# A change to a kernel

A Trainium2 kernel in raw Bass. Each change is traced through the code before it is run; then its result is given, and at the end why.

## The inputs

From the reference program:

~~~python
D_MODEL = 2048
BATCH = 1
SEQ = 256
DEPTH = 1
MLA_HEADS = 8
QK_NOPE = 128
QK_ROPE = 64
V_HEAD = 128
Q_LORA = 512
KV_LORA = 512
ROPE_THETA = 10000.0
SWA_Q_HEADS = 16
SWA_KV_HEADS = 2
SWA_GROUP = SWA_Q_HEADS // SWA_KV_HEADS
SWA_HEAD_DIM = 64
WINDOW = 128
BLOCK = 128
REL_BUCKETS = 32
REL_MAX_DIST = 128
MLP_HIDDEN = 4 * D_MODEL
EPS = 1e-6
MLA_WIDTH = MLA_HEADS * V_HEAD
SWA_WIDTH = SWA_Q_HEADS * SWA_HEAD_DIM
MIX_WIDTH = MLA_WIDTH + SWA_WIDTH
SWA_KV_WIDTH = SWA_KV_HEADS * SWA_HEAD_DIM
IN_WIDTH = Q_LORA + KV_LORA + QK_ROPE + SWA_WIDTH + 2 * SWA_KV_WIDTH
IN_SPLIT_POINTS = (
    Q_LORA,
    Q_LORA + KV_LORA,
    Q_LORA + KV_LORA + QK_ROPE,
    Q_LORA + KV_LORA + QK_ROPE + SWA_WIDTH,
    Q_LORA + KV_LORA + QK_ROPE + SWA_WIDTH + SWA_KV_WIDTH,
)
SGU_WIDTH = D_MODEL // 2
SGU_CHUNK = 128
SGU_GROUPS = 8
SGU_GROUP_DIM = SGU_WIDTH // SGU_GROUPS
HY_WIDTH = D_MODEL // 2
HY_ORDER = 2
HY_SHORT = 3
HY_EMB = 33
HY_BANDS = (HY_EMB - 1) // 2
def setup_inputs(seed=0):
    out = dict(first_inputs(seed))
    for name, value in second_inputs(seed + 1).items():
        if name != "x":
            out[name + "_2"] = value
    return out
def setup_inputs(seed=0):
    import zlib
    import numpy as np
    out = dict(_drawn_inputs(seed))
    spreads = {}
    factors = {'attn_norm': 3.325,
     'q_a_norm': 8.0,
     'kv_a_norm': 6.016,
     'sinks': 8.0,
     'b_ada_2': 8.0,
     'b_in_2': 8.0,
     'sgu_ln_g_2': 192.368,
     'sgu_ln_b_2': 200.0,
     'sgu_b_2': 200.0,
     'hy_conv_w_2': 2.876,
     'hy_conv_b_2': 8.0,
     'hy_w1_2': 7.767,
     'hy_b1_2': 8.0,
     'hy_w2_2': 6.526,
     'hy_b2_2': 8.0,
     'hy_freq_2': 8.0,
     'hy_w3_2': 5.813,
     'hy_skip_2': 2.994,
     'w_branch_b_2': 2.927,
     'b_o_2': 200.0,
     'ln1_b_2': 2.831,
     'b_m1_2': 8.0,
     'b_m2_2': 8.0,
     'ln2_b_2': 2.749,
     'sgu_w_2': 3.071}
    for name, (base, spread) in spreads.items():
        noise = np.random.default_rng([zlib.crc32(name.encode()), seed]).standard_normal(out[name].shape)
        drawn = base * np.exp(spread * noise) if base else spread * noise
        out[name] = __import__('jax').numpy.asarray(drawn.astype(out[name].dtype))
    for name, factor in factors.items():
        out[name] = (out[name] * factor).astype(out[name].dtype)
    return out
~~~

## The kernel

This version passes the check below. Parts that the changes do not touch are left out, as marked.

~~~python
import math
from contextlib import ExitStack
import concourse.bass as bass
import numpy as np
from concourse import mybir
F32 = mybir.dt.float32
F32R = mybir.dt.float32r
I32 = mybir.dt.int32
BF16 = mybir.dt.bfloat16
ALU = mybir.AluOpType
ACT = mybir.ActivationFunctionType
AX = mybir.AxisListType
P = 128
D = 2048
S = 256
NB = S // P
DC = D // P
Q_LORA = 512
KV_LORA = 512
# ... lines 20 to 23 left out
SWH = 16
SWD = 64
NPAIR = SWH // 2
# ... lines 27 to 31 left out
ALPHA = 2.0 ** 0.25
# ... lines 33 to 35 left out
TILE = 2048
RING = 5
HIGH = 3
T_IN, T_KR, T_QB, T_KVB, T_WOUT = 0, 18, 19, 22, 26
T_MLP1 = 42
T_Z = 170
T_BA, T_BB, T_WO, T_MLP2 = 242, 250, 258, 274
SWA_0, MLA_0 = 9, T_WOUT
LAST = (T_Z - 1, T_MLP2 - 1, 401)
FIRST = (T_Z, T_MLP2)
# ... lines 46 to 57 left out
U_IN, U_QB, U_KVB, U_WOUT, U_MLP1, U_Z = 0, 10, 16, 22, 30, 78
U_BA, U_BB, U_WO, U_MLP2, U_END = 114, 122, 130, 134, 182
# ... lines 60 to 66 stand in the diff
COND_STEPS = (*COND_STEPS, *(T_MLP2 + QT + UPT + 2 * i for i in range(N_ADA - len(COND_STEPS))))
EARLY = len(COND_MLP1) + len(COND_Z)
assert len(COND_STEPS) == N_ADA and EARLY + len(COND_LATE) == 80
WOUT_ORDER = [(n, k) for n in range(4) for k in range(2)] + [(0, 2), (1, 2), (0, 3), (1, 3), (2, 2), (2, 3), (3, 2), (3, 3)]
def stream_order():
    order, a = [("w", w) for w in range(T_MLP1 + 2)], 0
# ... lines 73 to 79 left out
ORDER = stream_order()
WHERE = {what: n for n, what in enumerate(ORDER)}
# ... lines 82 to 91 stand in the diff
    if w == T_KR:
        return "narrow", U_IN + 9, 0
    if w < T_QB:
        return "cross", U_IN + w // 2, 8 * (w % 2)
    if w < T_KVB:
        return "pair", U_QB + 2 * (w - T_QB), 0
    if w < T_KVB + 2:
        return "tok", U_KVB + w - T_KVB, 0
    if w < T_WOUT:
        return "pair", U_KVB + 2 * (w - T_KVB) - 2, 0
    if w < T_MLP1:
        n, kq = WOUT_ORDER[w - T_WOUT]
        return "tok", U_WOUT + n + (4 if kq >= 2 else 0), 4 * kq
    if T_Z <= w < T_BA:
        l = (0, 2, 1, 3)[w - T_Z] if w < T_Z + 4 else w - T_Z
        return "cross", U_Z + l // 2, 8 * (l % 2)
    if T_BA <= w < T_BB:
        return "whole", U_BA + w - T_BA, 0
    if T_BB <= w < T_WO:
        return "half", U_BA + w - T_BA, 0
    if T_WO <= w < T_MLP2:
        return "tok", U_WO + (w - T_WO) // 4, 4 * ((w - T_WO) % 4)
    t0, u0 = (T_MLP1, U_MLP1) if w < T_Z else (T_MLP2, U_MLP2)
    q, l = divmod(w - t0, QT)
    if w < t0 + 4:
        l = (0, 2, 1, 3)[l]
    if l < UPT:
        return "up", u0 + QU * q + l // 2, 8 * (l % 2)
    return "tok", u0 + QU * q + UPU + (l - UPT) // 4, 4 * (l % 4)
def begins(w):
    kind, u, k0 = job(w)
    return kind in ("whole", "half", "pair", "narrow") or k0 == 0 or T_WOUT <= w < T_MLP1 and k0 == 8
def ends(w):
    kind, u, k0 = job(w)
# ... lines 126 to 128 left out
        return k0 in (4, 12)
# ... lines 130 to 160 left out
def _program(nc, dram, out, ctx):
    names = {}
    def sem(name):
        if name not in names:
            names[name] = ctx.enter_context(nc.semaphore(name))
        return names[name]
    A0 = -(-nc.sbuf_base // 64) * 64
    ctx.enter_context(nc.sbuf_tensor("arena", [P, 53200], F32))
    def at(name, shape, dt, off):
        return nc.alloc_sbuf_tensor_at(name, shape, dt, offset=A0 + off)
    K = 1024
# ... lines 172 to 178 stand in the diff
    H = 112 * K
    hs = at("hs", [P, DC, 2 * S], F32R, H)
# ... lines 181 to 249 left out
    g1_row = at("g1_row", [P, D], F32, Z + 16 * K)
    g2_row = at("g2_row", [P, D], F32, Z + 16 * K)
    f_sum = at("f_sum", [P, NB, D], F32, Z + 24 * K)
    fn_row = at("fn_row", [P, D], F32, Z + 32 * K)
    bo_row = at("bo_row", [P, D], F32, Z + 24 * K)
# ... lines 255 to 272 left out
    mixs = at("mixs", [P, DC, 2 * S], F32R, H)
# ... lines 274 to 307 left out
    def f(ap):
        return ap.bitcast(F32)
    loaded = [sem(f"weights_loaded_{i}") for i in range(RING)]
    hi_ready, lo_ready = sem("hi_ready"), sem("lo_ready")
    tile_done = sem("tile_done")
    cross_ready, squared, act_hi = sem("cross_ready"), sem("squared"), sem("act_hi")
    psum_free = [sem(f"psum_free_{i}") for i in range(2)]
# ... lines 315 to 321 stand in the diff
    def summed(e, u, w):
        if T_QB <= w < T_KVB and u % 2 == 0:
            e.wait_ge(sem("half_done"), w - T_QB + 1)
        elif T_KVB + 2 <= w < T_WOUT and u % 2 == 0:
            e.wait_ge(sem("half_done"), w - T_QB - 1)
# ... lines 327 to 333 stand in the diff
        bank = turned_bank(4 + 2 * (n % 2))
        return bank if t is None else bank[:, :, t * P:t * P + P]
    def part_turned(p):
        return turned_part[:, p] if p < 4 else turned[:, p - 4]
    def part_xs(p, half):
        n, t = PARTS[p]
        a = half * S + (0 if t is None else t * P)
        return xs[:, 4 * n:4 * n + 4, a:a + (S if t is None else P)]
# ... lines 342 to 347 left out
    def block(n):
        return slice(512 * n, 512 * n + 512)
    blk = ctx.enter_context(nc.Block())
    @blk.sync
    def _(sp):
# ... lines 353 to 364 left out
        for t in range(NB):
            sp.dma_start(resid[:, t, :], dram["x"][:, t, :]).then_inc(sem("tokens_loaded"), 16)
        load(4)
        for n in range(RING, len(ORDER)):
            kind, k = ORDER[n - RING]
            if kind == "w":
                sp.wait_ge(tile_done, k + 1)
# ... lines 372 to 380 left out
    def _(pool):
# ... lines 382 to 415 left out
        pool.wait_ge(tile_done, T_Z)
        pool.dma_start(sgw[:], dram["sgw"]).then_inc(sem("sgu_loaded"), 16)
        pool.dma_start(sgb[:], dram["sgb"]).then_inc(sem("sgu_loaded"), 16)
        pool.wait_ge(sem("seam_turned"), since("f", "turned") + 6)
        pool.dma_start(parked, resid[:]).then_inc(sem("resid_moved"), 16)
# ... lines 421 to 434 left out
        pool.dma_start(resid[:], parked).then_inc(sem("resid_moved"), 16)
        pool.wait_ge(sem("resid_moved"), 32)
        pool.wait_ge(sem("conv_out"), 4)
        pool.dma_start(bo_row[:], dram["bo_row"]).then_inc(sem("rows_loaded"), 16)
        pool.wait_ge(sem("rows_loaded"), 16)
        pool.dma_start(fn_row[:], dram["fn_row"]).then_inc(sem("rows_loaded"), 16)
# ... lines 441 to 445 left out
        pool.dma_start(g1_row[:], gates[0:1].rearrange("a c p -> a (c p)").broadcast_to([P, D])).then_inc(
            sem("gate_loaded"), 16)
        pool.wait_ge(sem("gate_loaded"), 16)
        pool.wait_ge(evac_done, U_WO)
        pool.dma_start(bm_row[:], dram["bm_row"]).then_inc(sem("bm_loaded"), 16)
# ... lines 451 to 457 stand in the diff
        pool.wait_ge(sem("gate_stored"), 32)
        pool.dma_start(g2_row[:], gates[1:2].rearrange("a c p -> a (c p)").broadcast_to([P, D])).then_inc(
            sem("gate_loaded"), 16)
    @blk.tensor
    def _(pe):
        def weights_moved(w, rhs, k0, nj, u, off, first, last, ready):
            for j in range(nj):
# ... lines 465 to 467 left out
                for c in range(2):
                    a = off + (j * 2 + c) * P
                    o2 = acc(u)[:, c]
                    hi, lo = high(w)[:, a:a + P], w_lo[:, place(w) % RING, a:a + P]
# ... lines 472 to 475 left out
        def narrow(w, rhs, u):
            for k in range(DC):
                o2 = acc(u)[0:ROPE, 0]
                a = slice(k * ROPE, k * ROPE + ROPE)
                hi, lo = high(w)[:, a], w_lo[:, place(w) % RING, a]
# ... lines 481 to 484 left out
        def both_halves(w, rhs, k0, nj, u, first, last, ready, hook):
            for j in range(nj):
# ... lines 487 to 493 left out
                hi = [high(w)[:, (j * 2 + c) * P:(j * 2 + c) * P + P] for c in range(2)]
                lo = [w_lo[:, place(w) % RING, (j * 2 + c) * P:(j * 2 + c) * P + P] for c in range(2)]
# ... lines 496 to 498 left out
                for c in range(2):
                    mm = pe.matmul(out[c], hi[c], rhs[:, k, :], start=(first and j == 0), stop=end)
                if not end:
                    for c in range(2):
                        mm = pe.matmul(out[c][:, S:2 * S], lo[c], rhs[:, k, 0:S], start=False, stop=False)
            return mm
# ... lines 505 to 516 stand in the diff
                        o2 = ps[:, 2 * (u % 2) + t, :]
                        x_hi, x_lo = rhs[:, k, t * P:t * P + P], rhs[:, k, S + t * P:S + t * P + P]
                        pe.matmul(o2, x_hi, hi, start=False, stop=False)
                        pe.matmul(o2, x_lo, hi, start=False, stop=False)
                        mm = pe.matmul(o2, x_hi, lo, start=False, stop=(v == w and j == 3))
                    if t == 1:
                        mm.then_inc(tile_done, 1)
                if t == 0:
                    mm.then_inc(sem("half_done"), 1)
        def first_tiles(name, w):
            lo = since(name, "lo")
            pair = (w, w + 1)
            def high_part(v, k, t):
                u = job(v)[1]
                x = xs[:, k, :].rearrange("p (h t s) -> p h t s", h=2, t=2)[:, :, t, :]
                for c in range(2):
# ... lines 533 to 555 stand in the diff
                    for c in range(2):
                        a = (k * 2 + c) * P
                        mm = pe.matmul(ps[:, 2 * (u % 2) + c, S:2 * S], w_lo[:, place(v) % RING, a:a + P], xs[:, k, 0:S],
                                       start=False, stop=False)
                mm.then_inc(tile_done, 1)
        def turn_part(name, p):
            n, t = PARTS[p]
            if p in (0, 2):
                pe.wait_ge(sem("seam_normed"), since(name, "normed") + p // 2 + 1)
            else:
                pe.wait_ge(sem("seam_scaled"), since(name, "scaled") + {1: 1, 3: 2, 4: 3, 5: 4}[p])
            turn_block(n, 4 + 2 * (n % 2), range(NB) if t is None else (t,)).then_inc(sem("seam_turned"), 1)
        def tokens_moved(w, rhs, k0, u, first, last):
            for j in range(4):
                k = k0 + j
                a = j * 512
                hi, lo = high(w)[:, a:a + 512], w_lo[:, place(w) % RING, a:a + 512]
# ... lines 573 to 579 left out
        def tile(w, rhs, ready=None, hook=None):
            kind, u, k0 = job(w)
            first = begins(w)
            pe.wait_ge(lo_ready, w + 1)
            if first and u >= 2:
                pe.wait_ge(psum_free[u % 2], u // 2)
            if kind == "pair":
                weights_moved(w, rhs, 0, 4, u, 0, True, True, ready).then_inc(sem("half_done"), 1)
                if hook is not None:
                    hook()
                if u + 1 >= 2:
                    pe.wait_ge(psum_free[(u + 1) % 2], (u + 1) // 2)
                mm = weights_moved(w, rhs, 0, 4, u + 1, 1024, True, True, ready)
            elif kind == "tok":
                if ready is not None:
                    pe.wait_ge(*ready(k0 // 4))
                mm = tokens_moved(w, rhs, k0, u, first, ends(w))
            elif kind == "narrow":
                mm = narrow(w, rhs, u)
            elif kind in ("up", "cross", "whole"):
                mm = both_halves(w, rhs, k0, 8, u, first, ends(w), ready, hook)
            else:
                if hook is not None:
                    weights_moved(w, rhs, k0, 4, u, 0, first, False, ready)
                    hook()
                    mm = weights_moved(w, rhs, k0 + 4, 4, u, 1024, False, ends(w), ready)
                else:
                    mm = weights_moved(w, rhs, k0, 8, u, 0, first, ends(w), ready)
            mm.then_inc(tile_done, 1)
        def stats(src, n, first, last, bank=4):
# ... lines 610 to 813 left out
                    mm.then_inc(sem("spectrum_made"), 1)
# ... lines 815 to 824 stand in the diff
                    tile(w, xs, rhs_ready if w < t0 + 4 else None)
                    if after is not None and w == t0:
                        after()
                elif l < UPT + 4:
                    tile(w, hs, lambda g: (evac_done, u0 + QU * q + 2 * (g + 1)))
                else:
                    tile(w, hs)
                if t0 == T_MLP1:
                    filter_work(w - T_MLP1)
                if w == T_MLP2 + 2 * QT + 20:
                    pe.wait_ge(sem("gate_column"), 1)
                    turn_gate(80).then_inc(sem("gate_turned"), 1)
        def turn_out(n, t):
            if n < 2:
                pe.wait_ge(sem("seam_normed"), since("ln2", "normed") + 2 * t + n + 1)
            else:
                pe.wait_ge(sem("seam_scaled"), since("ln2", "scaled") + 2 * t + n - 1)
            if n == 3 and t == 0:
                pe.wait_ge(psum_free[(U_END - 1) % 2], (U_END - 1) // 2 + 1)
            mm = turn_block(n, (4, 6, 0, 2)[n], (t,))
            if t == 1:
                mm.then_inc(sem("seam_turned"), 1)
        mlp(T_MLP1, U_MLP1, lambda h: (sem("m_lo"), h // 2 + 1), after=lambda: m_turn(3))
# ... lines 848 to 871 left out
        def back(i):
            pe.wait_ge(sem("y_made"), i + 1)
            for c in range(4):
                for j in range(2):
                    for m in range(2):
# ... lines 877 to 886 stand in the diff
                stats(sq[:, 1], 1, True, True, bank=4 + j).then_inc(sem("v_summed"), 1)
# ... lines 888 to 919 left out
                turn_gate(32).then_inc(sem("gate_turned"), 1)
# ... lines 921 to 932 stand in the diff
    @blk.scalar
    def _(act):
# ... lines 935 to 943 stand in the diff
            m = columns_of(w)
            act.activation(high(w)[:, 0:m], stage[:, n % RING, 0:m], ACT.Copy).then_inc(hi_ready, 1)
# ... lines 946 to 952 left out
        def square_last(t):
            act.wait_ge(*((evac_done, U_Z) if t else (sem("first_half_added"), 1)))
            act.wait_ge(sem("block_squared"), 7 + t)
            act.activation(junk[:, t], resid[:, t, block(3)], ACT.Square, accum_out=sums[:, t, 3:4]).then_inc(
# ... lines 957 to 962 left out
        def token_root(a=slice(0, NB)):
            roots[1] += 1
            act.wait_ge(sem("token_var_ready"), roots[1])
            act.activation(root_[:, a], var[:, a], ACT.Sqrt).then_inc(sem("token_root_ready"), 1)
# ... lines 967 to 973 stand in the diff
                ins = act.activation(part_turned(p)[:, i], part_bank(p)[:, i], ACT.Identity,
                                     bias=mod[:, sh + k:sh + k + 1], scale=mod[:, sc + k:sc + k + 1])
# ... lines 976 to 983 stand in the diff
            if name == "f":
                return act.activation(a, a, ACT.Copy, scale=r_tok[:, t:t + 1])
            return act.activation(a, a, ACT.Identity, bias=rt[:, t:t + 1], scale=r_tok[:, t:t + 1])
        def into_stage(name, sh, sc, w):
            if name == "f":
                square_last(0)
            token_root(slice(0, 1))
# ... lines 991 to 1000 stand in the diff
            scale_part(name, 2, 1).then_inc(sem("seam_scaled"), 1)
            upper(name, 2, sh, sc)
            part_hi(name, 2)
            upper(name, 3, sh, sc)
            part_hi(name, 3)
            split(w + 2)
# ... lines 1007 to 1016 left out
        for g in range(4):
            act.wait_ge(sem(f"x_loaded_{g}"), 16)
            for i in range(4 * g, 4 * g + 4):
                act.activation(xin[:, i, 0:S], xraw[:, i, S:2 * S], ACT.Copy, scale=col("attn_norm", i)).then_inc(
# ... lines 1021 to 1031 left out
        def take_turned(b):
# ... lines 1033 to 1035 left out
            act.activation(prob_t[:, 0:4], ps[:, 6, :].rearrange("p (a b) -> p a b", b=P), ACT.Copy).then_inc(
                sem("probs_t_ready"), 1)
            act.activation(prob_t[:, 4:6], ps[:, 7, 0:2 * P].rearrange("p (a b) -> p a b", b=P), ACT.Copy).then_inc(
                sem("probs_t_ready"), 1)
        def take_cross(u, w, dst):
            b = 2 * (u % 2)
            act.wait_ge(tile_done, w + 1)
# ... lines 1043 to 1053 stand in the diff
        def swa_out(b):
            act.wait_ge(sem("values_ready"), b + 1)
            act.activation(q_swa[:, b, :], ps[:, 6, 0:S], ACT.Copy).then_inc(sem("attn_out"), 1)
        for w in range(T_IN, T_QB):
# ... lines 1058 to 1060 left out
            if w != 1:
                split(w + 2)
            if 0 < b < NPAIR:
                softmax_exp(b)
                act.activation(st[:, 22:26], st[:, 18:22], ACT.Exp).then_inc(sem("sink_exp"), 1)
# ... lines 1066 to 1071 stand in the diff
            if 1 <= b <= NPAIR:
                swa_out(b - 1)
            if w == 0:
                split(3)
                act.wait_ge(sem("tokens_loaded"), 16 * NB)
                for t in range(NB):
                    act.activation(aside[:, t], resid[:, t, :], ACT.Square, accum_out=sums[:, t, 0:1]).then_inc(
# ... lines 1079 to 1081 left out
            if w == SWA_0 - 1:
                softmax_exp(0)
                act.activation(st[:, 22:26], st[:, 18:22], ACT.Exp).then_inc(sem("sink_exp"), 1)
# ... lines 1085 to 1094 stand in the diff
                take_cross(job(w)[1], w, in_cross)
        def c_row_out(i):
            act.wait_ge(sem("c_rows"), i + 1)
            act.activation((r_q, r_kv)[i][:], ps[:, 4 + i, 0:S], ACT.Copy).then_inc(sem("c_taken"), 1)
        for w in range(T_QB, T_WOUT):
# ... lines 1100 to 1105 left out
            if w == T_QB + 2:
                act.wait_ge(tile_done, T_QB)
                act.wait_ge(sem("attn_out"), NPAIR)
                act.activation(xin[:, 0:NH, 0:S], q_swa[:], ACT.Copy).then_inc(sem("swa_hi"), 1)
            if w == T_QB + 1:
                act.wait_ge(sem("rope_spread"), 1)
                act.activation(k_rope[:], ps[:, 7, :].rearrange("p (c s) -> p c s", c=2), ACT.Copy).then_inc(
# ... lines 1113 to 1122 left out
        def head_take_turned(h):
            act.wait_ge(sem("head_turned"), h + 1)
            i = 3 * (h % 2)
            act.activation(prob_t[:, i:i + 3], ps[:, 6, 0:3 * P].rearrange("p (a b) -> p a b", b=P),
                           ACT.Copy).then_inc(sem("head_probs_t"), 1)
        def head_hi(h):
            act.wait_ge(sem("head_valued"), h + 1)
            act.activation(xin[:, NH + h, 0:S], ps[:, 7, 0:S], ACT.Copy).then_inc(sem("head_hi"), 1)
# ... lines 1131 to 1153 left out
        def take_up(u, w):
            i = up_count(u)
            b = 2 * (u % 2)
            act.wait_ge(tile_done, w + 1)
# ... lines 1158 to 1160 left out
            act.activation(tev[:, u % 2], ps[:, b:b + 2, S:2 * S], ACT.Copy).then_inc(cross_ready, 1)
            j = i % UPU
# ... lines 1163 to 1169 stand in the diff
            a = w - T_MLP1
            if a == 18:
                act.wait_ge(sem("hid_arg"), 1)
                act.activation(hid[0:64, :], hid_a[0:64, :], ACT.Sin).then_inc(sem("hid_sin"), 1)
            if a == 21:
# ... lines 1175 to 1177 left out
                act.activation(hid_k[:], hid[:], ACT.Copy).then_inc(sem("hid_hi"), 1)
            for i in range(4):
                if w == filter_tile(i) - 4:
                    act.wait_ge(sem("w3_loaded"), 64 * (i + 1))
                    act.activation(w3_hi[:], w3[:], ACT.Copy).then_inc(sem("w3_high"), 1)
# ... lines 1183 to 1187 left out
            for i in range(4):
                if w == filter_tile(i) + 6:
# ... lines 1190 to 1192 left out
                    act.activation(k_made[:, 1:4:2], ps[:, 5:8:2, :], ACT.Copy).then_inc(sem("odd_taken"), 1)
# ... lines 1194 to 1239 left out
        for w in range(T_Z, T_BA):
# ... lines 1241 to 1259 left out
            if ends(w):
# ... lines 1261 to 1268 left out
                else:
                    act.activation(tev[:, u % 2], ps[:, b:b + 2, S:2 * S], ACT.Copy).then_inc(cross_ready, 1)
# ... lines 1271 to 1278 left out
            if w in (T_Z + 19, T_Z + 21):
                j = (w - T_Z - 19) // 2
                act.wait_ge(sem("vn_turned"), j + 1)
                act.activation(vn_tok[:, j].rearrange("p (a b) -> p a b", a=2), ps[:, 6:8, :], ACT.Copy).then_inc(
                    sem("vn_taken"), 1)
            if w == T_Z + 29:
                act.wait_ge(sem("gated"), 1)
                act.activation(y_a[:, :, 0:S], z_v[:], ACT.Copy).then_inc(sem("ya_hi"), 1)
        def take_yb(half):
            act.wait_ge(sem("conv_out"), 3 + half)
            act.wait_ge(tile_done, T_BA)
            act.activation(y_b[:, 4 * half:4 * half + 4, 0:S], z_h[:, 4 * half:4 * half + 4, :],
                           ACT.Copy).then_inc(sem("yb_hi"), 1)
        def take_gate(i):
# ... lines 1293 to 1295 left out
            act.activation(gate_t[:], ps[0:DC, 6, 0:P], ACT.Copy).then_inc(sem("gate_taken"), 1)
# ... lines 1297 to 1305 left out
        def mix_hi(u):
            act.wait_ge(sem("mix_ready"), u - U_BB + 1)
            c = 2 * (u - U_BB)
            act.activation(mixs[:, c:c + 2, 0:S], tev[:, u % 2], ACT.Copy).then_inc(sem("mix_hi"), 1)
        for w in range(T_BB, T_WO):
            split(w + 2)
# ... lines 1312 to 1318 stand in the diff
        for w in range(T_MLP2, N_TILES):
            if T_MLP2 < w < N_TILES - 2:
                split(w + 2)
            kind, u, _ = job(w)
# ... lines 1323 to 1326 left out
        for t in range(NB):
            token_root(slice(t, t + 1))
            for n in (2, 3):
                scale_part("ln2", n, t).then_inc(sem("seam_scaled"), 1)
        for n in range(4):
            act.wait_ge(sem("seam_turned"), since("ln2", "turned") + n + 1)
# ... lines 1333 to 1343 left out
    def _(dve):
        done = [0]
        def link(ins):
            ins.then_inc(sem("vec_step"), 1)
            done[0] += 1
            dve.wait_ge(sem("vec_step"), done[0])
        tt, ts, stt = dve.tensor_tensor, dve.tensor_scalar, dve.scalar_tensor_tensor
        def split(w):
            slot = place(w) % RING
            dve.wait_ge(hi_ready, w + 1)
            m = columns_of(w)
            tt(w_lo[:, slot, 0:m], stage[:, slot, 0:m], f(high(w)[:, 0:m]), ALU.subtract).then_inc(lo_ready, 1)
        def rsqrt(bank, n, eps, dst, k):
            link(ts(va[:], ps[:, bank, 0:S], 1.0 / n, eps, ALU.mult, ALU.add))
            dve.nop().then_inc(sem("var_ready"), 1)
# ... lines 1359 to 1416 left out
        def softmax_norm(b, swa):
            prob = prob_of(b)
            dve.wait_ge(sem("exp_done"), 4 * (b + 1))
            if swa:
                dve.wait_ge(sem("sink_exp"), b + 1)
                link(tt(st[:, 14:18], st[:, 14:18], st[:, 22:26], ALU.add))
            link(dve.reciprocal(st[:, 26:30], st[:, 14:18]))
            r = st[:, 26:30].rearrange("p (h j) -> p h j", h=2)
            tt(prob[:, :, 0:P], prob[:, :, 0:P], r[:, :, 0:1].broadcast_to([P, 2, P]), ALU.mult)
            tt(prob[:, :, P:3 * P], prob[:, :, P:3 * P], r[:, :, 1:2].broadcast_to([P, 2, 2 * P]),
               ALU.mult).then_inc(sem("probs_ready"), 1)
        def latent(i):
            for c in range(LC):
                dve.wait_ge(sem("c_hi"), LC * i + c + 1)
                dst = (c_q, c_kv)[i]
                ins = stt(dst[:, c, S:2 * S], c_raw[:, 4 * i + c, :], col(("q_a_norm", "kv_a_norm")[i], c),
                          f(dst[:, c, 0:S]), ALU.mult, ALU.subtract)
            ins.then_inc(sem("latent_split"), 1)
        def fold_latent(i):
            dve.wait_ge(sem("c_squared"), i + 1)
            link(tt(sqf[:, 0:2], sqf[:, 0:2], sqf[:, 2:4], ALU.add))
            tt(sqf[:, 0], sqf[:, 0], sqf[:, 1], ALU.add).then_inc(sem("c_folded"), 1)
# ... lines 1439 to 1443 left out
        def positions():
# ... lines 1445 to 1451 left out
            tt(rel_part[:, 2], rel[:, 0], rel_part[:, 1], ALU.subtract).then_inc(sem("rel_split"), 1)
        def chunk_steps(ch):
# ... lines 1454 to 1460 left out
            stt(steps[:, ch % 2], pq, col("thr"), pk, ALU.subtract, ALU.is_ge).then_inc(sem("steps_ready"), 1)
# ... lines 1462 to 1477 left out
        for w in range(T_IN, T_QB):
            b = w - SWA_0
            if 0 < b < NPAIR:
                softmax_max(b, SWA_SCALE, bias[:, 2 * b:2 * b + 2, :], True)
# ... lines 1482 to 1488 stand in the diff
            if w == 2:
# ... lines 1490 to 1493 left out
            if w == 3:
                dve.wait_ge(sem("rx_spread"), 1)
                link(dve.tensor_copy(r_x[:], ps[:, 7, 0:S]))
                dve.nop().then_inc(sem("rx_taken"), 1)
                dve.wait_ge(cross_ready, 1)
                t = in_cross[:, 0]
                took(tt(t, acc(U_IN), t, ALU.add), U_IN)
# ... lines 1501 to 1506 stand in the diff
                summed(dve, u, w)
# ... lines 1508 to 1512 left out
            if w == SWA_0 - 2:
# ... lines 1514 to 1528 stand in the diff
        def head_max(h):
# ... lines 1530 to 1533 left out
            stt(prob, ps[:, 4 + h % 2, 0:3 * P], MLA_SCALE, mask[:], ALU.mult, ALU.add).then_inc(
# ... lines 1535 to 1600 left out
        for w in range(T_WOUT, T_MLP1):
# ... lines 1602 to 1611 left out
            if i == 14:
# ... lines 1613 to 1615 left out
                dve.nop().then_inc(sem("cond_made"), 1)
# ... lines 1617 to 1623 left out
        def condition(w):
            n = place(w) + 1
            kind, a = ORDER[n] if n < len(ORDER) else ("w", 0)
            if kind == "a":
                dve.wait_ge(loaded[n % RING], 16 * (n // RING + 1))
                src = stage[:, n % RING, :]
                stt(src, src, 1.0, cond[:], ALU.mult, ALU.mult, accum_out=mod[:, a:a + 1]).then_inc(ada_mac, 1)
        def take_up(u, second):
# ... lines 1632 to 1636 left out
            if second:
                k = 2 * i - 2 * 4 * UPU
                stt(t[:, 0], main[:, 0], col("b_m1", k), t[:, 0], ALU.add, ALU.add)
                took(stt(t[:, 1], main[:, 1], col("b_m1", k + 1), t[:, 1], ALU.add, ALU.add), u)
            else:
                took(tt(t, main, t, ALU.add), u)
            stt(t, t, 0.0, t, ALU.max, ALU.mult).then_inc(squared, 1)
            dve.wait_ge(act_hi, i + 1)
# ... lines 1645 to 1652 stand in the diff
                dve.wait_ge(sem("block_squared"), 4)
# ... lines 1654 to 1656 left out
            a = w - T_MLP1
# ... lines 1658 to 1663 left out
            if a == 22:
                dve.wait_ge(sem("hid_hi"), 1)
                tt(hid_k[64:P, :], hid[64:P, :], f(hid_k[64:P, :]), ALU.subtract).then_inc(sem("hid_split"), 1)
            for i in range(4):
                if w == filter_tile(i) - 3:
                    dve.wait_ge(sem("w3_high"), i + 1)
                    tt(w3_lo[:], w3[0:64], f(w3_hi[0:64]), ALU.subtract).then_inc(sem("w3_split"), 1)
# ... lines 1671 to 1677 left out
                if w == filter_tile(i) + 6:
                    dve.wait_ge(sem("odd_taken"), i + 1)
                    link(tt(k_made[:, 0:4:2], ps[:, 4:8:2, :], k_made[:, 1:4:2], ALU.add))
                    tt(k_made[:, 1:4:2], ps[:, 4:8:2, :], k_made[:, 1:4:2], ALU.subtract).then_inc(
# ... lines 1682 to 1684 left out
                if w == filter_tile(i) + 3:
                    tt(h_sd[:, 1], filt[:, 0], filt[:, 1], ALU.subtract).then_inc(sem("filters_added"), 1)
# ... lines 1687 to 1719 left out
        def gate_step(i, t, row):
            u = (U_MLP2, U_END)[i - 1] - 1
            last_wait(i, t)
            ins = tt(step_t[:, t], ps[:, 2 * (u % 2) + t, :], row[:, block(3)], ALU.mult)
            if t == 0:
                link(ins)
            else:
                took(ins, u)
        def gate_add(t):
            a = resid[:, t, block(3)]
            link(tt(a, a, step_t[:, t], ALU.add))
        def gate_stats(t):
            link(dve.bn_stats(moments[:, t, 3, :], resid[:, t, block(3)]))
            link(dve.bn_aggr(mean_var[:, t, :], moments[:, t]))
            if t == 1:
                dve.nop().then_inc(evac_done, 1)
        def root_of(name, t):
# ... lines 1737 to 1744 left out
            dve.nop().then_inc(sem("seam_rooted"), 1)
        def normed(name, n, t):
# ... lines 1747 to 1752 left out
        def lower(name, p, sh, sc):
            dve.wait_ge(sem("seam_turned"), since(name, "turned") + p + 1)
            n = PARTS[p][0]
            for i in range(2):
                k = 4 * n + i
                ins = ts(part_turned(p)[:, i], part_bank(p)[:, i], mod[:, sc + k:sc + k + 1], mod[:, sh + k:sh + k + 1],
# ... lines 1759 to 1764 stand in the diff
            if name == "f":
                add_scaled(0)
            else:
                gate_step(1, 0, g1_row)
                gate_add(0)
# ... lines 1770 to 1796 stand in the diff
            lower(name, 5, sh, sc)
            part_lo(name, 5)
        into_stage("f", 0, 16, T_Z)
        def join(i):
            dve.wait_ge(sem("odd_taken"), 4 + i + 1)
            link(tt(v_spec[:, 0:4:2], ps[:, 4:8:2, :], v_spec[:, 1:4:2], ALU.add))
            tt(v_spec[:, 1:4:2], ps[:, 4:8:2, :], v_spec[:, 1:4:2], ALU.subtract).then_inc(sem("u_taken"), 1)
# ... lines 1804 to 1813 left out
        def even_odd(i):
            tt(v_spec[:, 0:2], y_spec[:, 0:4:2], y_spec[:, 1:4:2], ALU.add)
            tt(v_spec[:, 2:4], y_spec[:, 0:4:2], y_spec[:, 1:4:2], ALU.subtract).then_inc(sem("y_made"), 1)
# ... lines 1817 to 1909 left out
        def yb_lo(half):
            dve.wait_ge(sem("yb_hi"), half + 1)
            tt(y_b[:, 4 * half:4 * half + 4, S:2 * S], z_h[:, 4 * half:4 * half + 4, :],
               f(y_b[:, 4 * half:4 * half + 4, 0:S]), ALU.subtract).then_inc(sem("yb_split"), 1)
# ... lines 1914 to 1928 left out
        def mix_lo(u):
            c = 2 * (u - U_BB)
            dve.wait_ge(sem("mix_hi"), u - U_BB + 1)
            tt(mixs[:, c:c + 2, S:2 * S], tev[:, u % 2], f(mixs[:, c:c + 2, 0:S]), ALU.subtract).then_inc(evac_done, 1)
        for w in range(T_BB, T_WO):
# ... lines 1934 to 1942 left out
            took(tt(t, acc(u), gate_b[:, c:c + 2, :], ALU.mult), u)
# ... lines 1944 to 1951 stand in the diff
                mix_lo(U_WO - 2)
                mix_lo(U_WO - 1)
            if w == T_WO + 12:
                second_scale()
# ... lines 1956 to 1976 stand in the diff
                    ins = tt(step_t[:, t], ps[:, 2 * (u % 2) + t, :], g1_row[:, b], ALU.mult)
                took(ins, u)
                for t in range(NB):
                    ins = tt(resid[:, t, b], resid[:, t, b], step_t[:, t], ALU.add)
# ... lines 1981 to 1984 left out
        for w in range(T_MLP2, N_TILES):
# ... lines 1986 to 1990 left out
            if w == T_MLP2 + 4:
                dve.wait_ge(sem("rows_loaded"), 64)
                dve.wait_ge(sem("seam_turned"), since("ln1", "turned") + 6)
# ... lines 1994 to 2046 left out
            dve.wait_ge(sem("seam_turned"), since("ln2", "turned") + n + 1)
# ... lines 2048 to 2068 left out
def lay_out(a):
# ... lines 2070 to 2072 left out
    pair = np.arange(SWH).reshape(2, NPAIR).T.reshape(-1)
# ... lines 2074 to 2086 left out
    def mlp(up, down):
        up, down = up[0], down[0]
        for q in range(4):
            t = tiles_of(up[:, q * D:(q + 1) * D], 8, D)
            yield by_halves(t) if q == 0 else t
            yield token_tiles(down[q * D:(q + 1) * D])
    first = np.concatenate([tiles_of(w_in, 9, D), kr, tiles_of(w_qb, 6, Q_LORA), v_b, tiles_of(k_b, 4, KV_LORA),
# ... lines 2094 to 2101 left out
    at = np.array([place(i) for i in range(N_TILES)])
# ... lines 2103 to 2137 left out
    before = np.where(k > q, 0.0, MASKED).astype(f32)
# ... lines 2139 to 2145 left out
    return {
# ... lines 2147 to 2149 left out
        "fn_row": np.tile(a["final_norm"].reshape(1, D), (P, 1)),
        "bo_row": np.tile(a["b_o_2"].reshape(1, D), (P, 1)),
# ... lines 2152 to 2182 left out
~~~

## The check

Each version is built for the chip and then run in the instruction-level simulator with its race detector on. The run must end, and the outputs must be finite and agree with the reference within bounds. A version can fail by a data race, a semaphore race, a deadlock, NaN or inf, wrong values, a read of memory that it has not written, or a refusal by the build. The simulator fills memory that was never written with NaN and refuses most reads of bytes that still belong to an earlier tile.

## Change 1, to the kernel above

~~~diff
--- before.py
+++ after.py
@@ -60,7 +60,7 @@
 QT, QU = 32, 12
 UPT, UPU = 16, 8
 N_ADA = 96
-COND_MLP1 = (*range(2, 25, 2), 26, 28, 32, 34, 36, 38, 40, 44, 46, 48, 50, 54, 56, 58, 60, 62, *range(64, 125, 2))
+COND_MLP1 = (*range(2, 25, 2), 26, 28, 32, 34, 36, 38, 40, 44, 46, 48, 50, 52, 54, 56, 58, 60, 62, *range(64, 123, 2))
 COND_Z = (4, 6, 14, 18, 20, 22)
 COND_LATE = tuple(range(T_BA - 4, T_WO + 10, 2))
 COND_STEPS = (*(T_MLP1 + a for a in COND_MLP1), *(T_Z + a for a in COND_Z), *COND_LATE)
@@ -82,10 +82,10 @@
 def place(w):
     return WHERE["w", w]
 def slot_of(w):
-    return (w - (w > T_Z) - (w > T_MLP2)) % HIGH
+    return (w - (w >= LAST[0]) - (w >= LAST[1])) % HIGH
 def freed(w):
-    for first in FIRST:
-        if first < w <= first + HIGH:
+    for last in LAST[:2]:
+        if last < w <= last + HIGH:
             return w - HIGH
     return w - HIGH + 1
 def job(w):
@@ -172,7 +172,7 @@
     stage = at("stage", [P, RING, TILE], F32, 0)
     w_lo = at("w_lo", [P, RING, TILE], F32R, 0)
     w_hi = at("w_hi", [P, HIGH, TILE], F32R, 40 * K)
-    w_first = at("w_first", [P, TILE], F32R, 144 * K + 32 * K)
+    w_last = at("w_last", [P, TILE], F32R, 144 * K + 32 * K)
     xs = at("xs", [P, DC, 2 * S], F32R, 64 * K)
     out_t = at("out_t", [P, DC, S], F32, 64 * K)
     resid = at("resid", [P, NB, D], F32, 96 * K)
@@ -315,7 +315,7 @@
     evac_done = sem("evac_done")
     ada_mac = sem("ada_mac")
     def since(name, what):
-        return {"normed": 2, "scaled": 4, "rooted": 2}.get(what, 6) * ("f", "ln1", "ln2").index(name)
+        return {"normed": 2, "scaled": 4, "rooted": 2, "lo": 7}.get(what, 6) * ("f", "ln1", "ln2").index(name)
     def acc(u):
         b = 2 * (u % 2)
         return ps[:, b:b + 2, 0:S]
@@ -327,7 +327,7 @@
         else:
             e.wait_ge(tile_done, w + 1)
     def high(w):
-        return w_first[:] if w in FIRST else w_hi[:, slot_of(w), :]
+        return w_last[:] if w in LAST[:2] else w_hi[:, slot_of(w), :]
     PARTS = ((0, 0), (1, 0), (0, 1), (1, 1), (2, None), (3, None))
     def part_bank(p):
         n, t = PARTS[p]
@@ -451,7 +451,7 @@
         pool.wait_ge(evac_done, U_MLP2)
         pool.dma_start(lg_row[:], dram["lg_row"]).then_inc(sem("rows_loaded"), 16)
         pool.wait_ge(sem("rows_loaded"), 48)
-        pool.wait_ge(tile_done, T_MLP2 + 1)
+        pool.wait_ge(tile_done, T_MLP2)
         pool.dma_start(lb_row[:], dram["lb_row"]).then_inc(sem("rows_loaded"), 16)
         pool.wait_ge(sem("gate_taken"), 2)
         pool.dma_start(gates[1], gate_t[:]).then_inc(sem("gate_stored"), 16)
@@ -505,12 +505,14 @@
         def last_tiles(w, rhs, hook):
             u = job(w)[1]
             for t in range(NB):
-                for v in (w - 1, w):
+                for v in (w - 2, w - 1, w):
                     if t == 0:
                         pe.wait_ge(lo_ready, v + 1)
                     for j in range(4):
-                        if hook is not None and t == 1 and v == w and j == 3:
-                            hook()
+                        if t == 1 and (v, j) == (w - 1, 3):
+                            hook(0)
+                        if t == 1 and (v, j) == (w, 0):
+                            hook(1)
                         k = job(v)[2] + j
                         a = j * 512
                         hi, lo = high(v)[:, a:a + 512], w_lo[:, place(v) % RING, a:a + 512]
@@ -533,23 +535,22 @@
                     o2 = ps[:, 2 * (u % 2) + c, :].rearrange("p (h t s) -> p h t s", h=2, t=2)[:, :, t, :]
                     a = (k * 2 + c) * P
                     pe.matmul(o2, high(v)[:, a:a + P], x, start=(k == 0 and t == 0), stop=False)
-            for g in range(2):
-                for v in pair:
-                    if g == 0:
-                        pe.wait_ge(hi_ready, v + 1)
-                        u = job(v)[1]
-                        pe.wait_ge(psum_free[u % 2], u // 2)
-                    pe.wait_ge(sem("seam_lo"), lo + g + 1)
-                    for k in range(4 * g, 4 * g + 4):
-                        high_part(v, k, 0)
+            for v in pair:
+                u = job(v)[1]
+                pe.wait_ge(hi_ready, v + 1)
+                pe.wait_ge(psum_free[u % 2], u // 2)
+                for k in range(8):
+                    if k % 4 == 0:
+                        pe.wait_ge(sem("seam_lo"), lo + k // 4 + 1)
+                    high_part(v, k, 0)
             turn_part(name, 2)
             turn_part(name, 3)
             for v in pair:
                 u = job(v)[1]
                 pe.wait_ge(lo_ready, v + 1)
                 for k in range(8):
-                    if k % 4 == 0:
-                        pe.wait_ge(sem("seam_lo"), lo + 3 + k // 4)
+                    if k in (0, 2, 4):
+                        pe.wait_ge(sem("seam_lo"), lo + 3 + k // 2)
                     if k == 4:
                         turn_part(name, 4 + v - w)
                     high_part(v, k, 1)
@@ -815,10 +816,10 @@
         def mlp(t0, u0, rhs_ready, after=None):
             for w in range(t0, t0 + 4 * QT):
                 q, l = divmod(w - t0, QT)
-                if w + 1 in LAST or w in FIRST:
+                if w + 1 in LAST or w + 2 in LAST or w in FIRST:
                     continue
                 if w in LAST:
-                    last_tiles(w, hs, (lambda: turn_part("f", 0)) if t0 == T_MLP1 else (lambda: turn_out(0, 0)))
+                    last_tiles(w, hs, (lambda p: turn_part("f", p)) if t0 == T_MLP1 else (lambda n: turn_out(n, 0)))
                 elif w - 1 in FIRST:
                     first_tiles("ln1", w - 1)
                 elif l < UPT:
@@ -877,10 +878,9 @@
                         mm = pe.matmul(conv_bank(c)[:, j * P:j * P + P], v_spec[:, 2 * j + m, c * P:c * P + P],
                                        idft[:, m, j * P:j * P + P], start=(m == 0), stop=(m == 1))
             mm.then_inc(sem("conv_made"), 1)
-        turn_part("f", 1)
         first_tiles("f", T_Z)
         for w in range(T_Z + 2, T_BA):
-            tile(w, xs, (lambda h: (sem("seam_lo"), since("f", "lo") + h // 2 + 3)) if w < T_Z + 4 else None)
+            tile(w, xs, (lambda h: (sem("seam_lo"), since("f", "lo") + h // 2 + 4)) if w < T_Z + 4 else None)
             if w in (T_Z + 10, T_Z + 14):
                 j = (w - T_Z - 10) // 4
                 pe.wait_ge(sem("v_folded"), j + 1)
@@ -921,12 +921,11 @@
         pe.wait_ge(sem("yb_split"), 2)
         for w in range(T_BB, T_WO):
             tile(w, y_b)
-        for w in range(T_WO, T_MLP2 - 2):
+        for w in range(T_WO, T_MLP2 - 3):
             tile(w, mixs, (lambda g: (evac_done, U_BB + 2 * (g + 1))) if w < T_WO + 4 else None)
-        last_tiles(T_MLP2 - 1, mixs, lambda: turn_part("ln1", 0))
-        turn_part("ln1", 1)
-        mlp(T_MLP2, U_MLP2, lambda h: (sem("seam_lo"), since("ln1", "lo") + h // 2 + 3))
-        for n in range(1, 4):
+        last_tiles(T_MLP2 - 1, mixs, lambda p: turn_part("ln1", p))
+        mlp(T_MLP2, U_MLP2, lambda h: (sem("seam_lo"), since("ln1", "lo") + h // 2 + 4))
+        for n in (2, 3):
             turn_out(n, 0)
         for n in range(4):
             turn_out(n, 1)
@@ -935,9 +934,9 @@
         def split(w):
             n = place(w)
             act.wait_ge(loaded[n % RING], 16 * (n // RING + 1))
-            if w == FIRST[0]:
+            if w == LAST[0]:
                 act.wait_ge(sem("spectrum_stored"), 64)
-            elif w == FIRST[1]:
+            elif w == LAST[1]:
                 act.wait_ge(sem("rows_used"), 1)
             elif w >= HIGH:
                 act.wait_ge(tile_done, freed(w))
@@ -967,7 +966,7 @@
         def upper(name, p, sh, sc):
             act.wait_ge(sem("seam_turned"), since(name, "turned") + p + 1)
             if p >= 4:
-                act.wait_ge(sem("seam_lo"), since(name, "lo") + 2 * p - 6)
+                act.wait_ge(sem("seam_lo"), since(name, "lo") + (2 if p == 4 else 5))
             n = PARTS[p][0]
             for i in (2, 3):
                 k = 4 * n + i
@@ -976,8 +975,10 @@
             ins.then_inc(sem("seam_upper"), 1)
         def part_hi(name, p):
             act.wait_ge(sem("seam_upper"), since(name, "upper") + p + 1)
-            act.wait_ge(sem("seam_lower"), since(name, "lower") + p + 1)
-            act.activation(part_xs(p, 0), part_turned(p), ACT.Copy).then_inc(sem("seam_hi"), 1)
+            if p != 2:
+                act.wait_ge(sem("seam_lower"), since(name, "lower") + p + 1)
+            c = slice(2 if p == 2 else 0, 4)
+            act.activation(part_xs(p, 0)[:, c], part_turned(p)[:, c], ACT.Copy).then_inc(sem("seam_hi"), 1)
         def scale_part(name, n, t):
             act.wait_ge(sem("seam_rooted"), since(name, "rooted") + t + 1)
             a = resid[:, t, block(n)]
@@ -991,10 +992,11 @@
             scale_part(name, 1, 0).then_inc(sem("seam_scaled"), 1)
             upper(name, 0, sh, sc)
             part_hi(name, 0)
+            upper(name, 1, sh, sc)
+            part_hi(name, 1)
+            split(w + 1)
             if name == "f":
                 square_last(1)
-            upper(name, 1, sh, sc)
-            part_hi(name, 1)
             token_root(slice(1, 2))
             scale_part(name, 2, 0)
             scale_part(name, 1, 1).then_inc(sem("seam_scaled"), 1)
@@ -1043,11 +1045,12 @@
             if u >= 2:
                 act.wait_ge(evac_done, u - 1)
             act.activation(dst[:, u % 2], ps[:, b:b + 2, S:2 * S], ACT.Copy).then_inc(cross_ready, 1)
-        def latent(i):
+        def latent_square(i):
             act.wait_ge(evac_done, U_IN + 7 + 2 * i)
             if i:
                 act.wait_ge(sem("c_summed"), 1)
             act.activation(sqf[:], c_raw[:, 4 * i:4 * i + 4, :], ACT.Square).then_inc(sem("c_squared"), 1)
+        def latent_hi(i):
             for c in range(LC):
                 act.activation((c_q, c_kv)[i][:, c, 0:S], c_raw[:, 4 * i + c, :], ACT.Copy,
                                scale=col(("q_a_norm", "kv_a_norm")[i], c)).then_inc(sem("c_hi"), 1)
@@ -1066,6 +1069,7 @@
             if 0 < b < NPAIR and ends(w - 1):
                 take_cross(job(w - 1)[1], w - 1, in_cross)
             if w == T_KR - 1:
+                latent_hi(0)
                 take_cross(job(w)[1], w, in_cross)
                 act.activation(warm[:], ones[:, 0:2], ACT.Sqrt)
                 token_root()
@@ -1085,10 +1089,11 @@
                 act.wait_ge(sem("vs_turned"), 1)
                 act.activation(vs_tok[:], ps[:, 7, 0:S].rearrange("p (a b) -> p a b", b=P), ACT.Copy).then_inc(
                     sem("vs_taken"), 1)
-            if w == T_KR - 4:
-                latent(0)
+            if w == T_KR - 2:
+                latent_square(0)
             if w == T_KR:
-                latent(1)
+                latent_square(1)
+                latent_hi(1)
             if w < SWA_0 and ends(w):
                 if w == 1:
                     act.wait_ge(sem("x_squared"), NB)
@@ -1163,7 +1168,8 @@
             act.wait_ge(squared, i + 1)
             act.activation(hs[:, 2 * j:2 * j + 2, 0:S], tev[:, u % 2], ACT.Copy).then_inc(act_hi, 1)
         for w in range(T_MLP1, T_Z):
-            split(w + 2)
+            if w < T_Z - 1:
+                split(w + 2)
             if w == T_MLP1:
                 square_block(3, U_MLP1)
                 m_hi(3)
@@ -1312,7 +1318,8 @@
             if w > T_BB:
                 mix_hi(U_BB + w - T_BB - 1)
         for w in range(T_WO, T_MLP2):
-            split(w + 2)
+            if w < T_MLP2 - 1:
+                split(w + 2)
             if w == T_WO:
                 mix_hi(U_WO - 1)
         into_stage("ln1", 48, 64, T_MLP2)
@@ -1482,7 +1489,7 @@
             if w == 0:
                 chunk_steps(0)
             split(w + 2)
-            if 0 <= b < NPAIR:
+            if 0 < b < NPAIR:
                 softmax_norm(b, True)
             if 0 < b < NPAIR and ends(w - 1):
                 take_in(job(w - 1)[1])
@@ -1501,6 +1508,8 @@
                 tt(k_swa[:], t[:, 0, :], r_x[:], ALU.mult)
                 tt(v_swa[:], t[:, 1, :], r_x[:], ALU.mult).then_inc(evac_done, 1)
             _, u, _ = job(w)
+            if w == T_KR - 1:
+                fold_latent(0)
             if 1 < w < SWA_0 and ends(w) or w == T_KR - 1:
                 take_in(u)
             if w == T_KR:
@@ -1514,15 +1523,13 @@
                 link(ts(ang[:], pos_f[:], col("inv"), None, ALU.mult))
             if w == SWA_0 - 1:
                 softmax_max(0, SWA_SCALE, bias[:, 0:2, :], True)
+                softmax_norm(0, True)
             if w == SWA_0 + 2:
                 turn_back(sin[:], ang[:], turns[:], 0.0, sem("angle_ready"))
             if w == SWA_0 + 4:
                 turn_back(cos[:], ang[:], turns[:], 0.25, sem("angle_ready"))
-            if w == T_KR - 4:
+            if w == T_KR - 1:
                 latent(0)
-            if w == T_KR - 3:
-                fold_latent(0)
-            if w == T_KR - 1:
                 latent_root(0)
         fold_latent(1)
         latent(1)
@@ -1645,8 +1652,9 @@
             tt(hs[:, 2 * j:2 * j + 2, S:2 * S], t, f(hs[:, 2 * j:2 * j + 2, 0:S]), ALU.subtract).then_inc(
                 evac_done, 1)
         for w in range(T_MLP1, T_Z):
-            split(w + 2)
-            condition(w + 2)
+            if w < T_Z - 1:
+                split(w + 2)
+                condition(w + 2)
             if w == T_MLP1:
                 m_lo(3)
             if w == T_MLP1 + 1:
@@ -1759,6 +1767,17 @@
                          ALU.mult, ALU.add)
             ins.then_inc(sem("seam_lower"), 1)
         def part_lo(name, p):
+            if p == 2:
+                dve.wait_ge(sem("seam_lower"), since(name, "lower") + p + 1)
+                a = slice(0, 2)
+                link(dve.tensor_copy(part_xs(p, 0)[:, a], part_turned(p)[:, a]))
+                tt(part_xs(p, 1)[:, a], part_turned(p)[:, a], f(part_xs(p, 0)[:, a]), ALU.subtract).then_inc(
+                    sem("seam_lo"), 1)
+                a = slice(2, 4)
+                dve.wait_ge(sem("seam_hi"), since(name, "hi") + p + 1)
+                tt(part_xs(p, 1)[:, a], part_turned(p)[:, a], f(part_xs(p, 0)[:, a]), ALU.subtract).then_inc(
+                    sem("seam_lo"), 1)
+                return
             dve.wait_ge(sem("seam_hi"), since(name, "hi") + p + 1)
             tt(part_xs(p, 1), part_turned(p), f(part_xs(p, 0)), ALU.subtract).then_inc(sem("seam_lo"), 1)
         def into_stage(name, sh, sc, w):
@@ -1770,27 +1789,23 @@
                 gate_stats(0)
             root_of(name, 0)
             normed(name, 0, 0)
+            lower(name, 0, sh, sc)
+            lower(name, 1, sh, sc)
+            part_lo(name, 0)
             if name == "ln1":
-                split(w)
-            lower(name, 0, sh, sc)
-            if name == "f":
+                gate_step(1, 1, g1_row)
+                part_lo(name, 1)
+                gate_add(1)
+                gate_stats(1)
+            else:
+                part_lo(name, 1)
                 add_scaled(1)
-            else:
-                gate_step(1, 1, g1_row)
-            part_lo(name, 0)
-            lower(name, 1, sh, sc)
-            if name == "ln1":
-                gate_add(1)
-            part_lo(name, 1)
-            if name == "ln1":
-                gate_stats(1)
             root_of(name, 1)
             normed(name, 0, 1)
             for p in (2, 3):
                 lower(name, p, sh, sc)
                 part_lo(name, p)
-            if name == "ln1":
-                split(w + 1)
+            split(w + 1)
             lower(name, 4, sh, sc)
             split(w + 2)
             part_lo(name, 4)
@@ -1944,8 +1959,19 @@
             tt(t, t, mixacc[:, c:c + 2, :], ALU.add).then_inc(sem("mix_ready"), 1)
         def moment(t, n):
             return dve.bn_stats(moments[:, t, n, :], resid[:, t, block(n)])
+        def residual_row(n):
+            b = block(n)
+            tt(bo_row[:, b], bo_row[:, b], g1_row[:, b], ALU.mult)
+            for t in range(NB):
+                ins = stt(resid[:, t, b], resid[:, t, b], ALPHA, fn_row[:, b], ALU.mult, ALU.mult)
+            link(ins)
+        def residual_bias(n):
+            b = block(n)
+            for t in range(NB):
+                ins = tt(resid[:, t, b], resid[:, t, b], bo_row[:, b], ALU.add)
+            link(ins)
         for w in range(T_WO, T_MLP2):
-            if w < T_MLP2 - 2:
+            if w < T_MLP2 - 1:
                 split(w + 2)
                 condition(w + 2)
             if w == T_WO:
@@ -1956,21 +1982,19 @@
             _, u, k0 = job(w)
             n = u - U_WO
             b = block(n)
-            if k0 == 4:
+            if k0 == 4 and n < 3:
                 if n == 0:
                     dve.wait_ge(sem("rows_loaded"), 32)
                     dve.wait_ge(sem("resid_moved"), 32)
                     dve.wait_ge(sem("gate_loaded"), 16)
-                tt(bo_row[:, b], bo_row[:, b], g1_row[:, b], ALU.mult)
-                for t in range(NB):
-                    ins = stt(resid[:, t, b], resid[:, t, b], ALPHA, fn_row[:, b], ALU.mult, ALU.mult)
-                link(ins)
-                if n == 3:
-                    dve.nop().then_inc(sem("rows_used"), 1)
-            if k0 == 8:
-                for t in range(NB):
-                    ins = tt(resid[:, t, b], resid[:, t, b], bo_row[:, b], ALU.add)
-                link(ins)
+                residual_row(n)
+            if k0 == 8 and n < 3:
+                residual_bias(n)
+            if w == T_WO + 10:
+                residual_row(3)
+                dve.nop().then_inc(sem("rows_used"), 1)
+            if w == T_WO + 11:
+                residual_bias(3)
             if ends(w) and w not in LAST:
                 summed(dve, u, w)
                 for t in range(NB):
~~~

### Trace

1. Hunks in the diff's order.
   - Schedule: `COND_MLP1` gains 52, loses 124.
   - `slot_of`/`freed`/`high`: the extra high buffer moves from tiles 170, 274 to 169, 273. `w_last` keeps the address of `w_first`, 144K+32K.
   - `since`: "lo" counts 7 per stage.
   - Pool: the `lb_row` wait becomes `T_MLP2`.
   - `last_tiles`: three tiles and two hooks, banks 4 and 6.
   - `first_tiles`: tile-outer order, new `seam_lo` values.
   - `mlp`, Z and WO loops: skips and ready counts move.
   - ACT: `split` guards, `upper`, `part_hi`, `into_stage`, latent halves, loop guards.
   - DVE: `softmax_norm(0)`, `fold_latent(0)`, `latent(0)`, split guards, `part_lo(2)` in halves, `into_stage` order, residual helpers.

2. Conditioning count. One entry added, one removed, so `EARLY` and the assertion on 80 hold. `stream_order` is partly left out; its printed start (tiles to T_MLP1+1) fits a step w that appends tile w+2 and then a column. The last MLP1 step is then 42+122=164, after tile 166. Tiles 167 to 171 occupy five consecutive ring places. The last COND_LATE step is 266, after tile 268, so 269 to 273 and 270 to 274 are clean too. Dropping `condition(171)` loses no column on that reading.

3. High slots. Tiles 166,167,168 have slots 1,2,0; 169 is `w_last`; 170 gives 169%3=1, 171 gives 2, 172 gives 0. `freed(170)=167` means tile 166 done, the old slot 1 tenant. `freed(171)=168` covers 167 and `freed(172)=169` covers 168. Tile 173: slot 1, wait 171, so 170 is done. Second seam: 270 slot 2, 271 slot 0, 272 slot 1, 273 `w_last`, 274 slot 2 (wait 271), 275 slot 0 (wait 272), 276 slot 1 (wait 273), 277 slot 2 (wait 275). Tiles 399, 400, 401 use slots 1, 2, 0, all distinct. No slot is overwritten early.

4. `w_last` tenancy. Is fn_row (Z+32K, with Z at 144K as `w_last` suggests) still read when 273 is split? ACT splits 273 at w=271 after `rows_used`. DVE issues it at T_WO+10=268 after `residual_row(3)`, whose `link(ins)` waits for the last fn_row reader. DVE needs only `split(270)` before that, so no cycle forms. Later, `lb_row` waits for `tile_done` 274, i.e. tile 273 finished. For 169 the wait is `spectrum_stored` 64, now one ACT iteration earlier; the producers' filter steps are left out. Skipping `filter_work(125)` depends on `filter_tile`, also left out.

5. Can three held tiles stall the ring? `last_tiles` at t=0 waits `lo_ready` 168, 169, 170; those splits sit in iterations 165, 166, 167. Loading 170 needs 165 and loading 171 needs 166, both before the held group. Loading 172 needs 167, which finishes first at t=1, before any hook. Tile 168 runs j=0..2, then `hook(0)`; tile 169 starts after `hook(1)`. Tile 166 (k0=0) starts the accumulation through `tile`; the three held ones never use start. Each v increments `tile_done` at t=1, three in all; `half_done` stays one.

6. Hooks against the seam, stage f. `turn_part(0)` needs normed 1: DVE does `add_scaled(0)`, `root_of`, `normed(0,0)`, all on the t=0 half. `turn_part(1)` needs scaled 1: ACT does `scale_part(1,0)` straight after the root. DVE `lower(0)`, `lower(1)` need turned 1 and 2. ACT `upper(0)`, `part_hi(0)`, `upper(1)`, `part_hi(1)` need the same, then `split(171)` needs `tile_done` 168, reached before `hook(0)`. DVE `gate_step(1,1)` in ln1 waits for the last tile only after both lowers, and PE needs nothing more to finish it. No cycle.

7. Is `square_last(1)` after `part_hi(1)` circular? It waits `evac_done` U_Z from `add_scaled(1)`, behind `part_lo(1)`, which needs `seam_hi` 2, already issued by ACT. It closes. PE's `psum_free[1]` for U_Z+1 also comes from that evacuation. U_Z uses banks 0,1 while the last MLP unit 77 is read from 2,3, so the first tile does not collide.

8. Transposes over PSUM. Part 2 reuses bank 4: normed 2 follows `lower(0)` and `part_lo(0)`, and the latter waits ACT's hi, issued after `upper(0)` was awaited. Part 3 reuses bank 6: scaled 2 follows `part_hi(1)`, which waited both upper and lower. The Trainium skill makes any two engines on one bank and quadrant a collision, so these waits are needed; they are present. Parts 4 and 5 come after `seam_lo` 5.

9. `seam_lo` counts: part 0 gives 1, part 1 gives 2, part 2 gives 3 and 4, then 5, 6, 7. PE t=1 waits for k=0,2,4 give 3, 4, 5. The second k half of tiles w+2 asks h//2+4; from the unchanged m_lo formula h=k//2, so h=4 and 6 ask for 6 and 7. `upper` for p=4 wants 2, for p=5 wants 5, the ends of parts 1 and 3. All agree.

10. Part 2 halves. Lower writes i=0,1 and DVE waits `seam_lower` before `tensor_copy`; `link` waits that copy before the subtraction, satisfying the skill's same-engine read-after-write warning. ACT writes slices 2:4 only, from `upper` outputs it awaited; DVE waits `seam_hi` 3 before reading them. The ranges are disjoint. The copy writes an F32R destination, the type ACT wrote; both operands are SBUF. The Trainium skill does not say how F32R rounds on a VectorE copy, but lo is formed from the value actually stored, so hi+lo remains consistent.

11. Splits on DVE: loop reaches 170, then `split(171)` and `split(172)`; ACT has the same sequence. ln1: 274 in the loop, 275 and 276 in the stage. `hi_ready` and `lo_ready` stay in tile order. PE waits `lo_ready` 172 only after turning part 4, which DVE does not need before `split(171)`.

12. `step_t[:,1]` now has `part_lo(1)` between its write and `gate_add(1)`. Is it ordered? The write goes through `took`, whose body is left out; `take_up` reads t immediately after `took` as well, consistent with `took` waiting. This does not give a visible fault.

13. Latents. `latent_square(0)` at w=16 wants evac 7; units to 6 are taken by w=14. DVE folds at 17 after `split(19)`, which needs only tile 16, and before `take_in(8)`. `latent_hi(0)` precedes ACT's `take_cross` of tile 17, so DVE `latent(0)` gets its four counts. `sqf` reuse waits `c_summed`. Where PE awaits `c_folded` is left out; before tile 16's end would deadlock.

14. `softmax_norm(0)` at w=8 follows `softmax_max(0)`; ACT's exp is also at w=8 and depends on that max. Residual block 3: row at 268, bias at 269, before the gate adds; `residual_bias(2)` precedes `residual_row(3)` in 268. The third stage's `turn_out(1,0)` now precedes the last tile's end. It needs normed(1) for t=0 to come before DVE's second gate step, and those DVE lines are left out. Bank 6 there is separate from the accumulator banks 2,3.

15. Weighing. No printed line gives a fault. The leftover risk is a deadlock in unseen places: `turn_out(1,0)`, `c_folded`, or the skipped filter step. The riskiest new access is DVE's own hi write for part 2, closed by `link(dve.tensor_copy(...))` and PE's wait of lo+3. The forecast is a pass.

Verdict before the run: it passes the check (chance of passing: 79 in 100).

### Result

The version passed the check. It also gave the right result on a Trainium2 chip.

## Why change 1 passed

A near version failed with a data race:

~~~text
RaceCondition: Single-core race (core 0)
READ(turned_part_131) without proper synchronization with prior op WRITE(turned_part_131) which is DVE instruction #728, but this READ is only synchronized with DVE instructions through #727.
[cut]
~~~

From that version to this one:

~~~diff
--- before.py
+++ after.py
@@ -1769,4 +1769,5 @@
         def part_lo(name, p):
             if p == 2:
+                dve.wait_ge(sem("seam_lower"), since(name, "lower") + p + 1)
                 a = slice(0, 2)
                 link(dve.tensor_copy(part_xs(p, 0)[:, a], part_turned(p)[:, a]))
@@ -1804,6 +1805,4 @@
             for p in (2, 3):
                 lower(name, p, sh, sc)
-                if p == 2:
-                    link(dve.nop())
                 part_lo(name, p)
             split(w + 1)
~~~

The easiest place to break was the new DVE path for part 2. `lower(name, 2, ...)` writes `part_turned(p)[:, 0:2]` and ends with `ins.then_inc(sem("seam_lower"), 1)`; the next DVE instruction, `dve.tensor_copy(part_xs(p, 0)[:, a], part_turned(p)[:, a])`, reads it. The Trainium skill's VectorE page says a same-engine read-after-write needs a semaphore. `part_lo` supplies it: `dve.wait_ge(sem("seam_lower"), since(name, "lower") + p + 1)`, where the count includes both writes of `lower`, since the increment rides on the second.

The near version lacked that wait and had `link(dve.nop())` between the two. Its message says the READ of `turned_part_131` was synchronized only through DVE #727, while the write was #728. The likely pair is the first `lower` instruction and the copy: the nop's own increment on `vec_step` proves nothing about the earlier engine write. The PSUM page gives the same rule: a nop's increment is not a completion signal.

In the remaining columns, ACT writes `2:4` and DVE waits `seam_hi` before subtracting, and `link` on the copy covers the first subtraction. The old form got its order by way of ACT: `part_hi` waited on `seam_lower` and DVE on `seam_hi`.

The trace in hindsight. The forecast was right. Step 10 decided it: it named the `seam_lower` wait before `tensor_copy` and the skill's read-after-write warning. Step 15 is right that the copy's write is "closed by `link(dve.tensor_copy(...))` and PE's wait of lo+3", but it ranks that write as the riskiest access and leaves out the copy's read of lower's output, which the `seam_lower` wait closes. Step 5 is false where it says that loading 170 needs 165 and loading 171 needs 166: on step 2's reading a conditioning column sits between tiles 166 and 167, so with five ring places loading 170 needs tile 166 and loading 171 needs that column. Tile 166 still finishes before the held group, so its finding of no stall on a held tile stands. The pass settles in the simulator the doubts over `turn_out(1, 0)`, `c_folded` and the skipped filter step. Steps 2, 4, 12, 13 and 14 leaned on left-out lines.

To carry over. When a VectorE step starts reading what the preceding VectorE instructions wrote, after previously being ordered through another engine, check for a wait on the semaphore that the writing instruction itself increments; a linked nop in between does not order it.
